# A change to a kernel

A Trainium2 kernel in raw Bass. Each change is traced through the code before it is run; then its result is given, and at the end why.

## The inputs

From the reference program:

~~~python
D_MODEL = 1024
BATCH = 1
SEQ = 512
DEPTH = 1
D_G = D_MODEL // 4
N_GROUPS = 5
D_MIX = N_GROUPS * D_G
N_SUB = 4
HEAD_DIM = D_G // N_SUB
CONV_A = 3
CONV_D = 31
CHUNK = 128
POOL_WINDOWS = (2, 4, 8, 16)
MEM_LEN = 256
LN_EPS = 1e-5
DEEPNORM_ALPHA = (2.0 * DEPTH) ** 0.25
DEEPNORM_BETA = (8.0 * DEPTH) ** -0.25
SPLIT_SIZES = (D_G, D_G, D_G, D_G, D_G, D_G, D_G, D_G, D_G, D_MIX)
D_IN = sum(SPLIT_SIZES)
SPLIT_OFFSETS = tuple(int(o) for o in np.cumsum(SPLIT_SIZES)[:-1])
DEPTH_2 = 2
N_MIXERS = 2
N_MLSTM = (DEPTH_2 + 1) // 2
N_HGRN = DEPTH_2 // 2
CHUNK_2 = 64
M_HEADS = 8
M_DV = D_MODEL // M_HEADS
M_DQK = M_DV // 2
M_QK = M_HEADS * M_DQK
M_V = M_HEADS * M_DV
M_PROJ = 2 * M_QK + 2 * M_V + 2 * M_HEADS
CONV_K = 4
IGATE_CAP = 15.0
HG_EXPAND = 128
HG_HEADS = D_MODEL // HG_EXPAND
HG_DK = HG_EXPAND
HG_DV = D_MODEL // HG_HEADS
HG_PROJ = 2 * HG_HEADS * HG_DK + 2 * D_MODEL
D_FF = 2816
N_EXPERTS = 8
TOP_K = 2
D_FF_EXPERT = D_FF // 2
EPS = 1e-6
NEG = -1e30
def setup_inputs(seed=0):
    out = dict(first_inputs(seed))
    for name, value in second_inputs(seed + 1).items():
        if name != "x":
            out[name + "_2"] = value
    return out
def setup_inputs(seed=0):
    import zlib
    import numpy as np
    out = dict(_drawn_inputs(seed))
    spreads = {}
    factors = {'mem': 3.363,
     'sg_ln_g': 8.0,
     'sg_ln_b': 8.0,
     'sg_b': 4.582,
     'pool_scale': 3.612,
     'cc_dw_b': 8.0,
     'cc_ln_g': 6.406,
     'cc_ln_b': 6.761,
     'w_kv': 3.581,
     'norm1_w_2': 5.624,
     'norm2_w_2': 3.582,
     'final_norm_w_2': 8.894,
     'm_i_bias_2': 8.0,
     'm_conv_b_2': 55.938,
     'm_norm_w_2': 8.0,
     'h_norm_w_2': 8.0}
    for name, (base, spread) in spreads.items():
        noise = np.random.default_rng([zlib.crc32(name.encode()), seed]).standard_normal(out[name].shape)
        drawn = base * np.exp(spread * noise) if base else spread * noise
        out[name] = __import__('jax').numpy.asarray(drawn.astype(out[name].dtype))
    for name, factor in factors.items():
        out[name] = (out[name] * factor).astype(out[name].dtype)
    return out
~~~

## The kernel

This version passes the check below. Parts that the changes do not touch are left out, as marked.

~~~python
from contextlib import ExitStack
import concourse.bass as bass
from concourse import mybir
F32 = mybir.dt.float32
U32 = mybir.dt.uint32
ALU = mybir.AluOpType
ACT = mybir.ActivationFunctionType
AX = mybir.AxisListType.X
P = 128
S = 512
ST = S // P
D = 1024
KD = D // P
# ... lines 14 to 16 left out
HEADS = 8
FF = 2816
FFE = FF // 2
KF = FF // P
KE = FFE // P
EXPERTS = 8
ALPHA = 2.0 ** 0.25
SLOTS = 8
# ... lines 25 to 38 stand in the diff
        out[name] = (at, at + n)
        at += n
    return out, at
PCOL, NPAR = columns(PARAMS)
CCOL, NCST = columns(CONSTS)
class Link:
    def __init__(self, sem):
        self.sem, self.n = sem, 0
    def on(self, eng):
        def step(ins):
            self.n += 1
            ins.then_inc(self.sem, 1)
            eng.wait_ge(self.sem, self.n)
            return ins
        return step
class Stream:
    def __init__(self):
        self.uses, self.last, self.done = [0] * SLOTS, [0] * SLOTS, 0
    def place(self, n, kt, dram):
        plan = Plan()
        plan.n, plan.kt, plan.dram = n, kt, dram
        plan.done = self.done
        plan.uses = list(self.uses)
# ... lines 62 to 69 left out
def rows(i, n):
    return slice(i * n, (i + 1) * n)
class Chip:
    def __init__(self, nc, ctx):
        self.nc, self.ctx = nc, ctx
        sb = self.sb
        self.X = sb("x_res", [P, KD, S])
        self.HN = sb("x_norm", [P, KD, S])
        self.A = sb("act", [P, 32, S])
        self.W = sb("work", [P, 18, S])
        self.ring = sb("ring", [P, SLOTS, SLOT])
# ... lines 81 to 83 left out
        self.ones256 = sb("ones256", [P, P])
        self.ones1024 = sb("ones1024", [P, P])
        self.ones = sb("ones", [P, P])
        self.lvl = sb("lvl", [P, 8, P], U32)
        self.sel = sb("sel", [HEADS, HEADS, P])
        self.sgw = sb("sgw", [P, 4, P])
        self.sgb = sb("sgb", [P, 2, P])
        self.plw = sb("plw", [P, 2, P])
        self.pw = sb("pw", [P, 2, DG])
        self.gw = sb("gw", [P, KD, 16])
        self.rw = sb("rw", [P, KD, EXPERTS])
# ... lines 95 to 100 stand in the diff
        self.evac = self.sem("blocks_out")
        self.vlink, self.alink, self.glink, self.plink = (Link(self.sem(n)) for n in
                                                          ("dve_step", "act_step", "pool_step", "pe_step"))
        self.norm_in, self.norm_mean, self.norm_cent, self.norm_sq, self.norm_var, self.norm_std = (
            self.sem(n) for n in ("norm_in", "norm_mean", "norm_centred", "norm_squared", "norm_var", "norm_std"))
        self.norms = self.means = self.waited = 0
        self.stored = self.sem("stored")
    def sb(self, name, shape, dt=F32):
        return self.ctx.enter_context(self.nc.sbuf_tensor("sb_" + name, shape, dt))
    def sem(self, name):
        return self.ctx.enter_context(self.nc.semaphore(name))
# ... lines 112 to 114 left out
    def c(self, name):
        a, b = CCOL[name]
        return self.cst[:, a:b]
def load_first(m, sp, plan):
    w = plan.kt * P
    for s in range(min(SLOTS, plan.n)):
        if plan.free[s]:
            sp.wait_ge(m.blocks_done, plan.free[s])
        sp.dma_start(m.ring[:, s, 0:w], plan.dram[s]).then_inc(m.loaded[s], 16)
def load_rest(m, sp, plan):
    w = plan.kt * P
    def load(b, s):
        sp.wait_ge(m.blocks_done, b + (plan.done + 1 - SLOTS))
        sp.dma_start(m.ring[:, s, 0:w], plan.dram[b]).then_inc(m.loaded[s], 16)
# ... lines 129 to 135 left out
def product(m, pe, plan, block, loop=True):
    def one(b, s, use):
        pe.wait_ge(m.loaded[s], use * 16 + 16 * (plan.uses[s] + 1))
        out = b + (plan.done + 1 - BANKS)
        if not isinstance(out, int) or out > 0:
            pe.wait_ge(m.evac, out)
        block(m.ps[:, s % BANKS, :], m.ring[:, s, :]).then_inc(m.blocks_done, 1)
# ... lines 143 to 164 left out
class Norm:
    def __init__(self, m, v, ones, sq, std, eps, centred, waits=True, bank=4):
# ... lines 167 to 170 left out
        self.v, self.ones, self.sq, self.std, self.eps, self.bank = v, ones, sq, std, eps, bank
        self.n = v.shape[1]
    def pe(self, m, pe):
        bank, nt = m.ps[:, self.bank, :], self.n
# ... lines 175 to 181 left out
        bank = m.ps[:, self.bank + 1, :]
# ... lines 183 to 185 left out
    def act(self, m, act):
# ... lines 187 to 192 left out
        m.nc.scalar.activation(self.std, m.ps[:, self.bank + 1, :], ACT.Sqrt, bias=self.eps).then_inc(m.norm_std, 1)
    def dve(self, m, dve):
# ... lines 195 to 199 left out
        m.vlink.on(dve)(m.nc.vector.reciprocal(self.std, self.std))
    def spread(self, n=None):
        return self.std.unsqueeze(1).broadcast_to([P, n or self.n, S])
def give(eng, ins, sem, count):
    ins.then_inc(sem, 1)
    eng.wait_ge(sem, count)
DA, DGT, XC, XA, BA, CA, V, U, Q, GATE = 0, 2, 4, 6, 8, 10, 12, 14, 16, 18
YA, YB, YC, YD, YE = 0, 2, 4, 6, 8
def stage_setup(m, a):
# ... lines 209 to 214 stand in the diff
        def _(sp):
            sp.dma_start(m.memT, a["memT"]).then_inc(m.s_mem, 16)
            load_first(m, sp, m.plans["kv"])
            sp.dma_start(m.X[:], a["xT"]).then_inc(m.s_x, 16)
        @block.scalar
        def _(act):
            for out, src in ((m.par[:], a["par"]), (m.cst[:], a["cst"]), (m.lvl[:], a["lvl"]), (m.sel[:], a["sel"]),
# ... lines 222 to 225 left out
                act.dma_start(out, src).then_inc(m.s_small, 16)
# ... lines 227 to 231 left out
            nc.scalar.activation(m.cond[:], m.p("c"), ACT.Silu).then_inc(m.alink.sem, 1)
            m.alink.n += 1
            act.wait_ge(m.alink.sem, m.alink.n)
        @block.vector
        def _(dve):
            step = m.vlink.on(dve)
            for t, v in ((m.ones128, 1 / P), (m.ones256, 1 / DG), (m.ones1024, 1 / D), (m.ones, 1.0)):
                step(nc.vector.memset(t[:], v))
        @block.gpsimd
        def _(pool):
# ... lines 242 to 247 stand in the diff
    m.kT, m.vm = A[:, 28, :].rearrange("p (j c) -> p j c", c=MEM), A[:, 29, :].rearrange("p (t c) -> p t c", c=DG)
    m.conv = W[:, 10:12, :]
    with nc.Block() as block:
        @block.sync
        def _(sp):
            load_first(m, sp, inn)
            load_rest(m, sp, inn)
            load_first(m, sp, out)
        @block.tensor
        def _(pe):
            pe.wait_ge(m.s_mem, 16)
            keys, values = by_features(m, m.memT, KD), by_tokens(m, m.memT, KD, 2)
            turn = iter((keys, keys, values, values))
            product(m, pe, kv, lambda bank, w: next(turn)(bank, w))
            pe.wait_ge(m.s_x, 16)
            product(m, pe, inn, by_features(m, m.X, KD))
        @block.scalar
        def _(act):
            step = m.alink.on(act)
            for b in range(4):
                act.wait_ge(m.blocks_done, kv.done + b + 1)
                if b < 2:
                    nc.scalar.activation(m.kT[:, b, :], m.ps[:, b, 0:MEM], ACT.Copy).then_inc(m.evac, 1)
                else:
                    nc.scalar.activation(m.vm[:, :, rows(b - 2, P)],
                                         m.ps[:, b, 0:2 * P].rearrange("p (t c) -> p t c", c=P),
                                         ACT.Copy).then_inc(m.evac, 1)
            for b in range(inn.n):
                act.wait_ge(m.blocks_done, inn.done + b + 1)
                how = (ACT.Sigmoid if DGT <= b < XC else ACT.Gelu_apprx_tanh if V <= b < Q else
                       ACT.Silu if b >= GATE else ACT.Copy)
                nc.scalar.activation(A[:, b, :], m.ps[:, b % BANKS, :], how).then_inc(m.evac, 1)
        @block.vector
        def _(dve):
            step = m.vlink.on(dve)
            ready = lambda tile: dve.wait_ge(m.evac, inn.done + tile)
# ... lines 284 to 320 left out
def stage_mix(m):
    nc, A, W, ps = m.nc, m.A, m.W, m.ps
    v, u, vT = A[:, V:V + 2, :], A[:, U:U + 2, :], A[:, 30:32, :].rearrange("p a (b c) -> p (a b) c", c=DG)
    y = lambda j: W[:, j:j + 2, :]
    gated = lambda j: A[:, GATE + j:GATE + j + 2, :]
# ... lines 326 to 331 left out
    (vn_ready, vt_ready, vt_out, mixed, mixed_used, conv_ready, conv_act, pw_done, pool_done, score, score_top, probs,
     probs_scaled, pt_ready, pt_out, pv_done, masked, y_out) = (m.sem("mix_" + n) for n in (
# ... lines 334 to 336 left out
    with nc.Block() as block:
        @block.gpsimd
        def _(pool):
            for h in range(4):
                last = nc.gpsimd.tensor_tensor(m.sgw[:, h, :], m.sgw[:, h, :], m.c("tri"), ALU.mult)
                give(pool, last, masked, h + 1)
        @block.tensor
        def _(pe):
# ... lines 345 to 359 left out
            last.then_inc(mixed, 1)
# ... lines 361 to 369 left out
            for h in range(4):
# ... lines 371 to 381 left out
                        last = nc.tensor.transpose(ps[:, 4 + k, rows(t, P)], prob[:, t, rows(k, P)], m.c("ident"))
                last.then_inc(pt_ready, 1)
                pe.wait_ge(pt_out, h + 1)
                if h == 0:
                    pe.wait_ge(y_out, 1)
# ... lines 387 to 415 left out
        def _(dve):
# ... lines 417 to 424 left out
            dve.wait_ge(mixed, 1)
# ... lines 426 to 457 left out
    nc, step = m.nc, m.vlink.on(dve)
# ... lines 459 to 462 left out
def stage_out(m):
# ... lines 464 to 466 left out
    with nc.Block() as block:
        @block.sync
        def _(sp):
            load_rest(m, sp, plan)
            load_first(m, sp, ada)
        @block.tensor
        def _(pe):
            product(m, pe, plan, by_features(m, m.W[:, 0:10, :], 10))
            norm.pe(m, pe)
        @block.vector
        def _(dve):
            for b in range(plan.n):
                dve.wait_ge(m.blocks_done, plan.done + b + 1)
                nc.vector.scalar_tensor_tensor(m.X[:, b, :], m.X[:, b, :], ALPHA, m.ps[:, b % BANKS, :], ALU.mult,
                                               ALU.add).then_inc(m.evac, 1)
            dve.wait_ge(m.evac, plan.done + plan.n)
            give(dve, nc.vector.memset(m.small[:, 0:1], 0.0), m.norm_in, norm.in_k)
            finish_norm_affine(m, dve, norm, lambda i: m.p("ln_g", i), lambda i: m.p("ln_b", i), m.X)
        @block.scalar
        def _(act):
            norm.act(m, act)
def stage_ada(m):
    nc, plan = m.nc, m.plans["ada"]
    with nc.Block() as block:
        @block.sync
        def _(sp):
            load_rest(m, sp, plan)
            load_first(m, sp, m.plans["m_in"])
        @block.tensor
        def _(pe):
            product(m, pe, plan, by_features(m, m.cond[:].unsqueeze(2), KD))
        @block.scalar
        def _(act):
            with act.Fori(0, plan.n // SLOTS) as i:
                for s in range(SLOTS):
                    act.wait_ge(m.blocks_done, i * SLOTS + (plan.done + s + 1))
                    nc.scalar.activation(m.mod[:, bass.ds(i * SLOTS + s, 1)], m.ps[:, s % BANKS, 0:1],
                                         ACT.Copy).then_inc(m.evac, 1)
        @block.vector
        def _(dve):
            step = m.vlink.on(dve)
            dve.wait_ge(m.evac, plan.done + plan.n)
            step(nc.vector.tensor_tensor(m.mod[:], m.mod[:], m.p("ada_b"), ALU.add))
            for layer in range(2):
                for half, w in ((0, "norm1"), (1, "norm2")):
                    at = layer * 48 + half * 24 + 8
                    step(nc.vector.tensor_scalar(m.mod[:, at:at + 8], m.mod[:, at:at + 8], 1.0, None, ALU.add))
                    step(nc.vector.tensor_tensor(m.mod[:, at:at + 8], m.mod[:, at:at + 8],
                                                 m.p(w, layer * 8, 8), ALU.mult))
# ... lines 516 to 519 left out
def gate_of(m, layer, half):
    return lambda i: m.mod[:, layer * 48 + half * 24 + 16 + i:layer * 48 + half * 24 + 17 + i]
def stage_modulate(m, layer, half):
    norm = Norm(m, m.X[:], m.ones1024[:], m.W[:, 0:8, :], m.W[:, 8, :], m.c("eps6"), False, waits=False)
    with m.nc.Block() as block:
        @block.tensor
        def _(pe):
            norm.pe(m, pe)
        @block.scalar
        def _(act):
            norm.act(m, act)
        @block.vector
        def _(dve):
            finish_norm_affine(m, dve, norm, scale_of(m, layer, half), shift_of(m, layer, half), m.HN)
def stage_m_project(m):
    nc, A, W, ps = m.nc, m.A, m.W, m.ps
# ... lines 536 to 539 left out
    gates, gate_in, gate_soft, f_ready, em_in, conv_in, c_ready, cT_ready = (m.sem("m_" + n) for n in (
        "gates", "gate_rows", "gate_funcs", "forget", "floor_in", "conv_in", "decay", "decay_turned"))
    with nc.Block() as block:
        @block.sync
        def _(sp):
            load_rest(m, sp, plan)
            load_first(m, sp, m.plans["m_out"])
# ... lines 547 to 582 left out
        def _(dve):
# ... lines 584 to 590 left out
            one = W[0:HEADS, 12, :]
# ... lines 592 to 614 left out
def stage_m_heads(m):
    nc, A, W, ps, g = m.nc, m.A, m.W, m.ps, m.g
    prob, den, sq = W[:, 0:4, :], W[:, 4, :], W[:, 5:6, :]
    dec = W[:, 6:10, :]
    spread, edge, decay, score, prob_ready, summed, h_out = (m.sem("mh_" + n) for n in (
# ... lines 620 to 622 left out
    with nc.Block() as block:
        @block.tensor
        def _(pe):
            for h in range(HEADS):
# ... lines 627 to 630 left out
                nc.tensor.matmul(ps[:, 7, :], m.sel[:, h, :], g["f"], start=True, stop=True).then_inc(spread, 1)
# ... lines 632 to 656 left out
        def _(dve):
            step = m.vlink.on(dve)
            for h in range(HEADS):
                dve.wait_ge(spread, h + 1)
# ... lines 661 to 683 left out
def stage_residual(m, name, act_in, kt, gate, nxt, halves=1):
    nc, plan = m.nc, m.plans[name]
    with nc.Block() as block:
        @block.sync
        def _(sp):
            load_rest(m, sp, plan)
            if nxt:
                load_first(m, sp, m.plans[nxt])
        @block.tensor
        def _(pe):
            parts = [by_features(m, act_in[:, h * kt:(h + 1) * kt, :], kt) for h in range(halves)]
            turn = iter(parts * plan.n)
            product(m, pe, plan, lambda bank, w: next(turn)(bank, w))
        @block.vector
        def _(dve):
            step = m.vlink.on(dve)
            for b in range(plan.n):
                dve.wait_ge(m.blocks_done, plan.done + b + 1)
                x = m.X[:, b // halves, :]
                nc.vector.scalar_tensor_tensor(x, m.ps[:, b % BANKS, :], gate(b // halves), x, ALU.mult,
                                               ALU.add).then_inc(m.evac, 1)
                if halves > 1:
                    dve.wait_ge(m.evac, plan.done + b + 1)
def stage_ffn(m):
    nc, A, W, ps = m.nc, m.A, m.W, m.ps
    plan = m.plans["ffn_up"]
    silu, = (m.sem("ffn_silu"),)
    pairs = SLOTS // 2
    with nc.Block() as block:
        @block.sync
        def _(sp):
            load_rest(m, sp, plan)
            load_first(m, sp, m.plans["ffn_down"])
        @block.tensor
        def _(pe):
            product(m, pe, plan, by_features(m, m.HN, KD))
        turns, rest = divmod(plan.n // 2, pairs)
        @block.scalar
        def _(act):
            def one(j, s):
                act.wait_ge(m.blocks_done, j * 2 + (plan.done + 1))
                out = j * 2 + (plan.done - 2)
                act.wait_ge(m.evac, out)
                nc.scalar.activation(W[:, s % 2, :], ps[:, 2 * s % BANKS, :], ACT.Silu).then_inc(silu, 1)
# ... lines 728 to 733 left out
        def _(dve):
            def one(j, s):
                dve.wait_ge(silu, j + 1)
                dve.wait_ge(m.blocks_done, j * 2 + (plan.done + 2))
                out = A[:, bass.ds(j, 1), :] if not isinstance(j, int) else A[:, j:j + 1, :]
                nc.vector.tensor_tensor(out, W[:, s % 2:s % 2 + 1, :], ps[:, (2 * s + 1) % BANKS:(2 * s + 1) % BANKS + 1, :],
                                        ALU.mult).then_inc(m.evac, 2)
# ... lines 741 to 749 left out
def stage_h_project(m):
    nc, A, W, ps = m.nc, m.A, m.W, m.ps
    plan = m.plans["h_in"]
    lb, oml, ex = m.small[:, 16:24], m.small[:, 24:32], m.small[:, 32:40]
    lb_in, lb_exp, both, log_in, log_out = (m.sem("h_" + n) for n in ("lb_in", "lb_exp", "sigmoids", "log_in", "logs"))
    with nc.Block() as block:
        @block.sync
        def _(sp):
            load_rest(m, sp, plan)
            load_first(m, sp, m.plans["h_out"])
        @block.tensor
        def _(pe):
            parts = by_features(m, m.HN, KD), by_tokens(m, m.HN, KD, ST)
            turn = iter([parts[0]] * 16 + [parts[1]] * 8 + [parts[0]] * 8)
            product(m, pe, plan, lambda bank, w: next(turn)(bank, w), loop=False)
        @block.scalar
        def _(act):
# ... lines 767 to 769 left out
            for b in range(plan.n):
                act.wait_ge(m.blocks_done, plan.done + b + 1)
                bank = ps[:, b % BANKS, :]
                if 8 <= b < 16:
                    nc.scalar.activation(W[:, b - 8, :], bank, ACT.Sigmoid, scale=-1.0).then_inc(both, 1)
                    nc.scalar.activation(A[:, b, :], bank, ACT.Sigmoid).then_inc(m.evac, 1)
                else:
                    nc.scalar.activation(A[:, b, :], bank, ACT.Copy if 16 <= b < 24 else ACT.Silu).then_inc(m.evac, 1)
# ... lines 778 to 783 left out
        def _(dve):
# ... lines 785 to 798 left out
            for h in range(HEADS):
                dve.wait_ge(m.evac, plan.done + 8 + h + 1)
                dve.wait_ge(both, h + 1)
# ... lines 802 to 810 left out
def stage_h_heads(m):
    nc, A, W, ps, H = m.nc, m.A, m.W, m.ps, m.HN
    t_ready, e_ready, q_ready, k_ready, level_done, level_out, edge_in, cross_in, cross_done, cross_out, head_in, \
        head_done, h_out = (m.sem("hh_" + n) for n in (
# ... lines 815 to 818 left out
    eq, ek, q1, k1, k0 = W[:, 14, :], W[:, 15, :], W[:, 16, :], W[:, 17, :], W[:, 8, 0:P]
    norms = [Norm(m, A[:, h:h + 1, :], m.ones128[:], H[:, 6:7, :], H[:, 7, :], m.c("eps6"), False, bank=4)
             for h in range(HEADS)]
    with nc.Block() as block:
# ... lines 823 to 879 left out
        def _(pool):
            for h in range(HEADS):
                for j in range(1, LEVELS):
                    n = h * 7 + j
                    pool.wait_ge(e_ready, n)
                    if n > 2:
                        pool.wait_ge(level_done, h * LEVELS + j - 1 if j > 2 else h * LEVELS)
                    give(pool, nc.gpsimd.tensor_tensor(H[:, 4 + j % 2, :], W[:, h, :], H[:, j % 2, :], ALU.mult),
                         k_ready, n)
        @block.vector
        def _(dve):
# ... lines 891 to 902 left out
            for h in range(HEADS):
# ... lines 904 to 907 left out
                for j in range(1, LEVELS):
# ... lines 909 to 917 left out
                    if j == 1:
# ... lines 919 to 923 left out
                        give(dve, nc.vector.tensor_scalar(k0, k1[:, 0:P], eq[:, 2 * P - 1:2 * P], None, ALU.mult),
# ... lines 925 to 928 left out
                norms[h].dve(m, dve)
                step(nc.vector.scalar_tensor_tensor(q, q, m.p("h_norm", h), norms[h].std, ALU.mult, ALU.mult))
                step(nc.vector.tensor_tensor(q, q, A[:, 24 + h, :], ALU.mult))
def stage_route(m):
    nc, A, W, ps = m.nc, m.A, m.W, m.ps
# ... lines 934 to 945 stand in the diff
            for t in range(ST):
                for k in range(KD):
# ... lines 948 to 969 stand in the diff
            dve.wait_ge(scored, 1)
            step(nc.vector.tensor_copy(logits, ps[:, 4, 0:ST * EXPERTS].rearrange("p (t e) -> p t e", e=EXPERTS)))
# ... lines 972 to 993 stand in the diff
    total = up + down
# ... lines 995 to 1053 stand in the diff
    ready = m.sem("out_ready")
    with nc.Block() as block:
        @block.tensor
        def _(pe):
            norm.pe(m, pe)
        @block.scalar
        def _(act):
            norm.act(m, act)
        @block.vector
        def _(dve):
            norm.dve(m, dve)
            for i in range(KD):
                nc.vector.scalar_tensor_tensor(m.HN[:, i, :], m.X[:, i, :], m.p("final", i), norm.std, ALU.mult,
                                               ALU.mult).then_inc(ready, 1)
        @block.sync
        def _(sp):
            for i in range(KD):
                sp.wait_ge(ready, i + 1)
                sp.dma_start(a["out"][:, i, :], m.HN[:, i, :]).then_inc(m.stored, 16)
            sp.wait_ge(m.stored, 16 * KD)
def program(nc, a, upto=99):
    with ExitStack() as ctx:
# ... lines 1076 to 1086 left out
        stage_residual(m, "m_out", m.A[:, 8:16, :], KD, gate_of(m, 0, 0), "ffn_up")
        stage_modulate(m, 0, 1)
        stage_ffn(m)
        stage_residual(m, "ffn_down", m.A, KE, gate_of(m, 0, 1), "h_in", halves=2)
        stage_modulate(m, 1, 0)
        stage_h_project(m)
        stage_h_heads(m)
        stage_residual(m, "h_out", m.A[:, 0:8, :], KD, gate_of(m, 1, 0), None)
# ... lines 1095 to 1100 stand in the diff
                @block.sync
                def _(sp):
                    sp.dma_start(a["dbg"][:, 0:8], m.X[:]).then_inc(m.stored, 16)
                    sp.dma_start(a["dbg"][:, 8:40], m.A[:]).then_inc(m.stored, 16)
                    sp.dma_start(a["dbg"][:, 40:58], m.W[:]).then_inc(m.stored, 16)
                    sp.dma_start(a["dbg"][:, 58, 0:96], m.mod[:]).then_inc(m.stored, 16)
                    sp.wait_ge(m.stored, 64 + 16 * KD)
def by_tile(np, v):
    return v.reshape(-1, P).T
def weight_blocks(np, w):
    k, n = w.shape
    return w.reshape(k // P, P, n // P, P).transpose(2, 1, 0, 3).reshape(n // P, P, k)
def lay_out(np, i):
# ... lines 1114 to 1116 left out
    row = lambda v: np.pad(v.reshape(HEADS, 1), ((0, P - HEADS), (0, 0)))
# ... lines 1118 to 1122 left out
               "lb": i["h_lb_logits_2"], "h_norm": i["h_norm_w_2"]}
    out["par"] = np.concatenate([by_tile(np, vectors[n]) if n in vectors else
                                 row(i["m_i_bias_2"] if n == "mi_b" else i["m_f_bias_2"]) for n, _ in PARAMS], 1)
    s, t = np.arange(P)[:, None], np.arange(P)[None, :]
    win = np.array([[2, 4], [8, 16]])[:, :, None].repeat(64, 2).reshape(2, P).T
    consts = {"ident": s == t, "tri": s <= t, "neg": np.where(s > t, -BIG, 0.0),
# ... lines 1129 to 1135 stand in the diff
    out["sel"] = np.repeat(np.eye(HEADS)[:, :, None], P, 2)
    out["sgw"] = i["sg_w"][0].transpose(2, 0, 1)
    out["sgb"] = i["sg_b"][0]
    out["plw"] = i["pool_w"][0]
    tiles = lambda w: w.reshape(-1, P, w.shape[1]).transpose(1, 0, 2)
    out["pw"] = tiles(i["cc_pw_w"][0])
    out["rw"] = tiles(i["moe_router_2"][0])
    m_in, up = i["m_w_in_2"][0], 2 * HEADS
    out["gw"] = tiles(m_in[:, -up:])
    order = [12, 13, 14, 15, 10, 11, 0, 1, 2, 3, 4, 5, 8, 9, 6, 7, 16, 17] + list(range(18, 28))
    out["w_in"] = weight_blocks(np, i["w_in"][0])[order]
# ... lines 1147 to 1155 left out
    down = i["ffn_w_down_2"][0].reshape(2, KE, P, KD, P).transpose(3, 0, 2, 1, 4)
# ... lines 1157 to 1160 left out
def kernel(**inputs):
# ... lines 1162 to 1171 left out
    got = r.results[0]["out"]
    return np.ascontiguousarray(got.transpose(2, 1, 0)).reshape(1, S, D)
~~~

## The check

Each version is built for the chip and then run in the instruction-level simulator with its race detector on. The run must end, and the outputs must be finite and agree with the reference within bounds. A version can fail by a data race, a semaphore race, a deadlock, NaN or inf, wrong values, a read of memory that it has not written, or a refusal by the build. The simulator fills memory that was never written with NaN and refuses most reads of bytes that still belong to an earlier tile. The race detector takes semaphore waits and drains, with what follows from them, as order. Queue order serves between TensorE's matmuls and transposes, except in the row-tile case below; on another engine it does not order a compute instruction's write after an earlier compute instruction's read, whatever the distance. It also counts as data races, when nothing orders them, two engines on one PSUM bank and 32-partition quadrant, reads included; two matmuls from different row tiles of one tiling mode into one bank and quadrant; and two Pool instructions in which different Q7 cores both read or both write the same 16 partitions, the cores being counted from each operand's start partition. A wait on an engine's compute instruction covers its earlier compute instructions. Most reads of SBUF or PSUM bytes last written under another tensor's name are refused, padding included.

## Change 1, to the kernel above

~~~diff
--- before.py
+++ after.py
@@ -25,14 +25,18 @@
 SLOT = 11 * P
 BANKS = 4
 BIG = 1e30
+CAP = 192
+PASSES = -(-S // CAP)
+TAIL = CAP - P
+ROWS = EXPERTS * CAP
 PARAMS = [("conv_a", TAPS_A * 2), ("sg_g", 2), ("sg_b", 2), ("pool_s", 2), ("dw_w", TAPS_D * 2), ("dw_b", 2),
           ("cc_g", 2), ("cc_b", 2), ("ln_g", 8), ("ln_b", 8), ("c", 8), ("ada_b", 96), ("norm1", 16),
           ("norm2", 16), ("final", 8), ("m_conv_w", TAPS_M * 8), ("m_conv_b", 8), ("m_norm", 8),
           ("lb", 8), ("h_norm", 8), ("mi_b", 1), ("mf_b", 1)]
 CONSTS = [("ident", P), ("tri", P), ("neg", P), ("restart", S), ("pinv", 32), ("pwin", 2), ("eps5", 1),
-          ("eps6", 1), ("iota", EXPERTS), ("one", 1)]
+          ("eps6", 1), ("iota", EXPERTS), ("one", 1), ("before", P), ("first_row", EXPERTS), ("tok_id", ST)]
 STREAM = [("kv", 4, KD), ("in", 28, KD), ("out", 8, 10), ("ada", 96, KD), ("m_in", 24, KD), ("m_out", 8, KD),
-          ("ffn_up", 2 * KF, KD), ("ffn_down", 16, KE), ("h_in", 32, KD), ("h_out", 8, KD), ("moe", 30, KE)]
+          ("ffn_up", 2 * KF, KD), ("ffn_down", 16, KE), ("h_in", 32, KD), ("h_out", 8, KD)]
 def columns(table):
     at, out = 0, {}
     for name, n in table:
@@ -95,6 +99,13 @@
         self.mod = sb("mod", [P, 96])
         self.cond = sb("cond", [P, KD])
         self.small = sb("small", [P, 64])
+        self.table = sb("table", [P, 3 * ST + 2 * EXPERTS + 1], U32)
+        self.zero = sb("zero", [EXPERTS, PASSES * CAP], U32)
+        self.w12 = sb("w12", [P, 2 * ST])
+        dram = lambda n, shape, dt=F32: nc.dram_tensor(n, shape, dt, kind="Internal").ap()
+        self.d_tokens = dram("tokens_of_expert", (PASSES * ROWS, 1), U32)
+        self.d_rows = dram("normed_rows", (S, D))
+        self.d_result = dram("expert_rows", (PASSES * ROWS, D))
         self.ps = ctx.enter_context(nc.psum_tensor("banks", [P, 8, S], F32))
         self.loaded = [self.sem(f"slot{s}_loaded") for s in range(SLOTS)]
         self.blocks_done = self.sem("blocks_done")
@@ -209,6 +220,7 @@
     nc = m.nc
     m.s_small, m.s_x, m.s_mem, m.s_gel, m.s_const = (m.sem(n) for n in ("small_loaded", "x_loaded", "mem_loaded",
                                                                         "table_loaded", "consts_set"))
+    m.s_zero = m.sem("table_cleared")
     m.memT = m.W[:, 14:18, :].rearrange("p a (b c) -> p (a b) c", c=MEM)
     with nc.Block() as block:
         @block.sync
@@ -242,6 +254,9 @@
             step = m.glink.on(pool)
             for lo, j in ((0, 64), (64, 0)):
                 step(nc.gpsimd.memset(m.plw[lo:lo + 64, :, j:j + 64], 0.0))
+            step(nc.gpsimd.memset(m.zero[:], 0))
+            pool.dma_start(m.d_tokens.rearrange("(e r) o -> e (r o)", e=EXPERTS), m.zero[:]).then_inc(m.s_zero, 16)
+            pool.wait_ge(m.s_zero, 16)
 def stage_project(m):
     nc, A, W = m.nc, m.A, m.W
     kv, inn, out = m.plans["kv"], m.plans["in"], m.plans["out"]
@@ -934,12 +949,15 @@
     tok = lambda i: W[:, i, 0:ST * EXPERTS].rearrange("p (t e) -> p t e", e=EXPERTS)
     col = lambda i: m.small[:, rows(i, ST)]
     wide = lambda c: c.unsqueeze(2).broadcast_to([P, ST, EXPERTS])
-    iota = m.c("iota").unsqueeze(1).broadcast_to([P, ST, EXPERTS])
-    logits, l2, eq, one1, one2 = (tok(i) for i in range(5))
-    top1, top2, at, w1, w2 = (col(i) for i in range(5))
-    gT = W[0:EXPERTS, 6, :]
-    scored, exp_in, exp_out, gate_in, gate_t, gate_rows, spread, spread_out = (m.sem("r_" + n) for n in (
-        "logits", "exp_in", "exp", "gates", "gates_turned", "gate_rows", "spread", "spread_out"))
+    over = lambda n: m.c(n).unsqueeze(1).broadcast_to([P, ST, EXPERTS])
+    logits, l2, eq, one1, one2, both, place = (tok(i) for i in range(7))
+    top1, top2, at, slot1, slot2 = (col(i) for i in range(5))
+    most = m.small[:, 20:21]
+    w1, w2 = m.w12[:, 0:ST], m.w12[:, ST:2 * ST]
+    turned = W[:, 8:16, :].rearrange("p (t a) c -> p t (a c)", t=ST)
+    scored, exp_in, exp_out, chosen, placed, tables, scattered, row_ready, row_out, row_stored = (
+        m.sem("r_" + n) for n in ("logits", "exp_in", "exp", "chosen", "ranks", "tables", "scattered", "row_turned",
+                                  "row_out", "row_stored"))
     with nc.Block() as block:
         @block.tensor
         def _(pe):
@@ -948,22 +966,41 @@
                     last = nc.tensor.matmul(ps[:, 4, rows(t, EXPERTS)], m.HN[:, k, rows(t, P)], m.rw[:, k, :],
                                             start=(k == 0), stop=(k == KD - 1))
             last.then_inc(scored, 1)
-            pe.wait_ge(gate_in, 1)
             for t in range(ST):
-                last = nc.tensor.transpose(ps[0:EXPERTS, 5, rows(t, P)], one1[:, t, :], m.c("ident"))
-            last.then_inc(gate_t, 1)
-            pe.wait_ge(gate_rows, 1)
-            for e in range(EXPERTS):
-                if e >= 2:
-                    pe.wait_ge(spread_out, e - 1)
-                nc.tensor.matmul(ps[:, 6 + e % 2, :], m.sel[:, e, :], gT, start=True, stop=True).then_inc(spread, 1)
+                if t >= 2:
+                    pe.wait_ge(row_out, t - 1)
+                for k in range(KD):
+                    last = nc.tensor.transpose(ps[:, 2 * (t % 2) + k // 4, rows(k % 4, P)], m.HN[:, k, rows(t, P)],
+                                               m.c("ident"))
+                last.then_inc(row_ready, 1)
+            pe.wait_ge(chosen, 1)
+            for t in range(ST):
+                for s in range(t + 1):
+                    nc.tensor.matmul(ps[:, 5, rows(t, EXPERTS)], m.c("before") if s == t else m.ones[:],
+                                     both[:, s, :], start=(s == 0), stop=(s == t))
+            for s in range(ST):
+                last = nc.tensor.matmul(ps[:, 5, rows(ST, EXPERTS)], m.ones[:], both[:, s, :], start=(s == 0),
+                                        stop=(s == ST - 1))
+            last.then_inc(placed, 1)
         @block.scalar
         def _(act):
+            for t in range(ST):
+                act.wait_ge(row_ready, t + 1)
+                give(act, nc.scalar.activation(turned[:, t, :].rearrange("p (a c) -> p a c", c=S),
+                                               ps[:, 2 * (t % 2):2 * (t % 2) + 2, :], ACT.Copy), row_out, t + 1)
+                act.dma_start(m.d_rows[rows(t, P), :], turned[:, t, :]).then_inc(row_stored, 16)
             act.wait_ge(exp_in, 1)
             give(act, nc.scalar.activation(w2, w2, ACT.Exp), exp_out, 1)
-            for e in range(EXPERTS):
-                act.wait_ge(spread, e + 1)
-                give(act, nc.scalar.activation(A[:, e, :], ps[:, 6 + e % 2, :], ACT.Copy), spread_out, e + 1)
+            act.wait_ge(row_stored, 16 * ST)
+        @block.gpsimd
+        def _(pool):
+            pool.wait_ge(tables, 1)
+            for j in range(2):
+                for t in range(ST):
+                    nc.gpsimd.indirect_dma_start(
+                        m.d_tokens, bass.IndirectOffsetOnAxis(ap=m.table[:, j * ST + t:j * ST + t + 1], axis=0),
+                        m.table[:, 2 * ST + t:2 * ST + t + 1], None).then_inc(scattered, 16)
+            pool.wait_ge(scattered, 16 * 2 * ST)
         @block.vector
         def _(dve):
             step = m.vlink.on(dve)
@@ -972,22 +1009,32 @@
             def best(l, top, one):
                 step(nc.vector.tensor_reduce(top, l, AX, ALU.max))
                 step(nc.vector.tensor_tensor(eq, l, wide(top), ALU.is_equal))
-                step(nc.vector.tensor_tensor(eq, eq, iota, ALU.mult))
+                step(nc.vector.tensor_tensor(eq, eq, over("iota"), ALU.mult))
                 step(nc.vector.tensor_reduce(at, eq, AX, ALU.min))
-                step(nc.vector.tensor_tensor(one, iota, wide(at), ALU.is_equal))
+                step(nc.vector.tensor_tensor(one, over("iota"), wide(at), ALU.is_equal))
             best(logits, top1, one1)
             step(nc.vector.scalar_tensor_tensor(l2, one1, -BIG, logits, ALU.mult, ALU.add))
             best(l2, top2, one2)
+            give(dve, nc.vector.tensor_tensor(both, one1, one2, ALU.add), chosen, 1)
             give(dve, nc.vector.tensor_tensor(w2, top2, top1, ALU.subtract), exp_in, 1)
             dve.wait_ge(exp_out, 1)
             step(nc.vector.tensor_scalar(w1, w2, 1.0, None, ALU.add))
             step(nc.vector.reciprocal(w1, w1))
             step(nc.vector.tensor_tensor(w2, w2, w1, ALU.mult))
-            step(nc.vector.tensor_tensor(one1, one1, wide(w1), ALU.mult))
-            step(nc.vector.tensor_tensor(one2, one2, wide(w2), ALU.mult))
-            give(dve, nc.vector.tensor_tensor(one1, one1, one2, ALU.add), gate_in, 1)
-            dve.wait_ge(gate_t, 1)
-            give(dve, nc.vector.tensor_copy(gT, ps[0:EXPERTS, 5, :]), gate_rows, 1)
+            dve.wait_ge(placed, 1)
+            ranks = ps[:, 5, 0:(ST + 1) * EXPERTS].rearrange("p (t e) -> p t e", e=EXPERTS)
+            step(nc.vector.tensor_tensor(place, ranks[:, 0:ST, :], over("first_row"), ALU.add))
+            for n in range(1, PASSES):
+                step(nc.vector.tensor_scalar(eq, ranks[:, 0:ST, :], float(n * CAP), float(ROWS - CAP), ALU.is_ge,
+                                             ALU.mult))
+                step(nc.vector.tensor_tensor(place, place, eq, ALU.add))
+            for one, slot in ((one1, slot1), (one2, slot2)):
+                step(nc.vector.tensor_tensor(one, one, place, ALU.mult))
+                step(nc.vector.tensor_reduce(slot, one, AX, ALU.add))
+            step(nc.vector.tensor_reduce(most, ranks[:, ST, :], AX, ALU.max))
+            step(nc.vector.tensor_copy(m.table[:, 3 * ST + 2 * EXPERTS:], most))
+            step(nc.vector.tensor_copy(m.table[:, 2 * ST:3 * ST], m.c("tok_id")))
+            give(dve, nc.vector.tensor_copy(m.table[:, 0:2 * ST], m.small[:, 3 * ST:5 * ST]), tables, 1)
 def stage_experts(m, a):
     nc, A, W, ps = m.nc, m.A, m.W, m.ps
     up, down = 2 * KE, KD
@@ -995,59 +1042,189 @@
     done = m.stream.done
     used = [len(range(s, total, SLOTS)) for s in range(SLOTS)]
     uses = list(m.stream.uses)
-    silu, gated, hidden = m.sem("e_silu"), m.sem("e_gated"), m.sem("e_hidden")
-    gate2 = gate_of(m, 1, 1)
-    with nc.Block() as block:
+    per_pass = EXPERTS * total
+    rows_of = lambda i: m.table[:, 3 * ST + i * EXPERTS:3 * ST + (i + 1) * EXPERTS]
+    most = m.table[0:1, 3 * ST + 2 * EXPERTS:3 * ST + 2 * EXPERTS + 1]
+    tokens = m.d_tokens.rearrange("(p e r) o -> p r (e o)", e=EXPERTS, r=CAP)
+    order = m.sem("e_order")
+    BUFS = 4
+    got = [(W[:, 4 * i:4 * i + 2, :].rearrange("p a c -> p (a c)"),
+            W[0:TAIL, 4 * i + 2:4 * i + 4, :].rearrange("p a c -> p (a c)")) for i in range(BUFS)]
+    three = lambda t: t.rearrange("p a c -> p (a c)").rearrange("p (k c) -> p k c", c=CAP)
+    flat = A[:].rearrange("p a c -> p (a c)")
+    hid = flat[:, 24 * S:24 * S + KE * CAP].rearrange("p (k c) -> p k c", c=CAP)
+    yT = three(A[:, 29:32, :])
+    silu_t = [W[:, 16 + i, 0:CAP] for i in range(2)]
+    out_rows = [m.HN[:, 0:2, :], m.HN[0:TAIL, 2:4, :]]
+    idx_in, got_in, turned, turned_out, silu, hidden, y_out, y_turned, y_rows, y_stored, gathers = (
+        m.sem("e_" + n) for n in ("rows_in", "gathered", "turned", "turned_out", "silu", "hidden", "y", "y_turned",
+                                  "y_rows", "y_stored", "pass_done"))
+    got_sem = [m.sem(f"e_gathered{i}") for i in range(BUFS)]
+    def passes(eng, body):
+        body(0)
+        n = eng.value_load(most, min_val=0, max_val=S)
+        with eng.If(n > CAP):
+            with eng.Fori(1, PASSES) as p:
+                body(p)
+    with nc.Block() as block:
+        @block.gpsimd
+        def _(pool):
+            def body(p):
+                if not isinstance(p, int):
+                    pool.wait_ge(y_stored, p * (32 * EXPERTS) + 16)
+                pool.dma_start(rows_of(0), tokens[p, 0:P, :],
+                               allow_slow_non_contiguous=True).then_inc(idx_in, 16)
+                pool.dma_start(rows_of(1)[0:TAIL, :], tokens[p, P:CAP, :],
+                               allow_slow_non_contiguous=True).then_inc(idx_in, 16)
+                pool.wait_ge(idx_in, p * 32 + 32)
+                pool.sem_inc(order, 1)
+                for e in range(EXPERTS):
+                    if e >= BUFS:
+                        pool.wait_ge(turned, p * EXPERTS + (e - BUFS + 1))
+                        pool.sem_inc(order, 1)
+                    for i, n in ((0, P), (1, TAIL)):
+                        nc.gpsimd.indirect_dma_start(
+                            got[e % BUFS][i], None, m.d_rows,
+                            bass.IndirectOffsetOnAxis(ap=rows_of(i)[0:n, e:e + 1], axis=0)
+                        ).then_inc(got_sem[e % BUFS], 16)
+            passes(pool, body)
         @block.sync
         def _(sp):
-            with sp.Fori(0, EXPERTS) as e:
-                for b in range(total):
-                    s = b % SLOTS
-                    prev = b - SLOTS if b >= SLOTS else (used[s] - 1) * SLOTS + s - total
-                    sp.wait_ge(m.blocks_done, e * total + (done + prev + 1))
-                    src = a["w_moe_up"][e * up + b] if b < up else a["w_moe_down"][e * down + (b - up)]
-                    w = D if b < up else FFE
-                    sp.dma_start(m.ring[:, s, 0:w], src).then_inc(m.loaded[s], 16)
-        @block.tensor
-        def _(pe):
-            with pe.Fori(0, EXPERTS) as e:
-                for b in range(total):
-                    s = b % SLOTS
-                    pe.wait_ge(m.loaded[s], e * (16 * used[s]) + 16 * (uses[s] + b // SLOTS + 1))
-                    prev = b - BANKS if b >= BANKS else max(range(b, total, BANKS)) - total
-                    pe.wait_ge(m.evac, e * total + (done + prev + 1))
-                    kt, act = (KD, m.HN) if b < up else (KE, A[:, 8:8 + KE, :])
-                    if b == up:
-                        pe.wait_ge(hidden, e * KE + KE)
-                    for k in range(kt):
-                        last = nc.tensor.matmul(ps[:, b % BANKS, :], m.ring[:, s, rows(k, P)], act[:, k, :],
-                                                start=(k == 0), stop=(k == kt - 1))
-                    last.then_inc(m.blocks_done, 1)
+            def body(p):
+                with sp.Fori(0, EXPERTS) as e:
+                    for b in range(total):
+                        s = b % SLOTS
+                        prev = b - SLOTS if b >= SLOTS else (used[s] - 1) * SLOTS + s - total
+                        sp.wait_ge(m.blocks_done, p * per_pass + e * total + (done + prev + 1))
+                        src = a["w_moe_up"][e * up + b] if b < up else a["w_moe_down"][e * down + (b - up)]
+                        w = D if b < up else FFE
+                        sp.dma_start(m.ring[:, s, 0:w], src).then_inc(m.loaded[s], 16)
+            passes(sp, body)
+        @block.tensor
+        def _(pe):
+            def body(p):
+                for e in range(EXPERTS):
+                    pe.wait_ge(got_sem[e % BUFS], p * (32 * (EXPERTS // BUFS)) + 32 * (e // BUFS + 1))
+                    if not isinstance(p, int) or e:
+                        pe.wait_ge(turned_out, p * EXPERTS + e)
+                    for k in range(KD):
+                        bank, col = 4 + k // 2, (k % 2) * CAP
+                        nc.tensor.transpose(ps[:, bank, col:col + P], got[e % BUFS][0][:, rows(k, P)], m.c("ident"))
+                        last = nc.tensor.transpose(ps[:, bank, col + P:col + CAP], got[e % BUFS][1][:, rows(k, P)],
+                                                   m.c("ident")[0:TAIL, 0:TAIL])
+                    last.then_inc(turned, 1)
+                pe.wait_ge(turned_out, p * EXPERTS + EXPERTS)
+                pe.sem_inc(order, 1)
+                with pe.Fori(0, EXPERTS) as e:
+                    for b in range(total):
+                        s = b % SLOTS
+                        pe.wait_ge(m.loaded[s], p * (16 * used[s] * EXPERTS) + e * (16 * used[s]) +
+                                   16 * (uses[s] + b // SLOTS + 1))
+                        prev = b - BANKS if b >= BANKS else max(range(b, total, BANKS)) - total
+                        pe.wait_ge(m.evac, p * per_pass + e * total + (done + prev + 1))
+                        kt = KD if b < up else KE
+                        if b == up:
+                            pe.wait_ge(hidden, p * (KE * EXPERTS) + e * KE + KE)
+                        for k in range(kt):
+                            act = flat[:, bass.ds(e * (3 * S) + k * CAP, CAP)] if b < up else hid[:, k, :]
+                            last = nc.tensor.matmul(ps[:, b % BANKS, 0:CAP], m.ring[:, s, rows(k, P)], act,
+                                                    start=(k == 0), stop=(k == kt - 1))
+                        last.then_inc(m.blocks_done, 1)
+                    pe.wait_ge(m.evac, p * per_pass + e * total + (done + total))
+                    pe.wait_ge(turned_out, p * EXPERTS + EXPERTS)
+                    pe.wait_ge(y_rows, p * EXPERTS + e + 1)
+                    for k in range(KD):
+                        nc.tensor.transpose(ps[:, 4 + k // 4, rows(k % 4, P)], yT[:, k, 0:P], m.c("ident"))
+                        last = nc.tensor.transpose(ps[0:TAIL, 6 + k // 4, rows(k % 4, P)], yT[:, k, P:CAP],
+                                                   m.c("ident"))
+                    last.then_inc(y_turned, 1)
+            passes(pe, body)
         @block.scalar
         def _(act):
-            with act.Fori(0, EXPERTS) as e:
-                for j in range(KE):
-                    act.wait_ge(m.blocks_done, e * total + (done + 2 * j + 1))
-                    act.wait_ge(m.evac, e * total + (done + 2 * (j - 1) if j > 1 else done + 2 * (j - 1 + KE) - total))
-                    nc.scalar.activation(W[:, j % 2, :], ps[:, 2 * j % BANKS, :], ACT.Silu).then_inc(silu, 1)
-        @block.vector
-        def _(dve):
-            with dve.Fori(0, EXPERTS) as e:
-                for j in range(KE):
-                    dve.wait_ge(silu, e * KE + (j + 1))
-                    dve.wait_ge(m.blocks_done, e * total + (done + 2 * j + 2))
-                    t = W[:, 2 + j % 2, :]
-                    nc.vector.tensor_tensor(t, W[:, j % 2, :], ps[:, (2 * j + 1) % BANKS, :],
-                                            ALU.mult).then_inc(m.evac, 2)
-                    dve.wait_ge(m.evac, e * total + (done + 2 * j + 2))
-                    nc.vector.tensor_tensor(A[:, 8 + j:9 + j, :], t.unsqueeze(1), A[:, bass.ds(e, 1), :],
-                                            ALU.mult).then_inc(hidden, 1)
-                for d in range(KD):
-                    b = up + d
-                    dve.wait_ge(m.blocks_done, e * total + (done + b + 1))
-                    nc.vector.scalar_tensor_tensor(m.X[:, d, :], ps[:, b % BANKS, :], gate2(d), m.X[:, d, :],
-                                                   ALU.mult, ALU.add).then_inc(m.evac, 1)
-                dve.wait_ge(m.evac, e * total + (done + total))
+            def body(p):
+                for e in range(EXPERTS):
+                    act.wait_ge(turned, p * EXPERTS + (e + 1))
+                    give(act, nc.scalar.activation(
+                        flat[:, 3 * S * e:3 * S * (e + 1)].rearrange("p (b c) -> p b c", c=2 * CAP),
+                        ps[:, 4:8, 0:2 * CAP], ACT.Copy), turned_out, p * EXPERTS + (e + 1))
+                with act.Fori(0, EXPERTS) as e:
+                    base = p * per_pass + e * total
+                    for j in range(KE):
+                        act.wait_ge(m.blocks_done, base + (done + 2 * j + 1))
+                        act.wait_ge(m.evac, base + (done + 2 * (j - 1) if j > 1 else done + 2 * (j - 1 + KE) - total))
+                        nc.scalar.activation(silu_t[j % 2], ps[:, 2 * j % BANKS, 0:CAP], ACT.Silu).then_inc(silu, 1)
+                    for d in range(down):
+                        b = up + d
+                        act.wait_ge(m.blocks_done, base + (done + b + 1))
+                        nc.scalar.activation(yT[:, d, :], ps[:, b % BANKS, 0:CAP], ACT.Copy).then_inc(m.evac, 1)
+                    act.wait_ge(y_turned, p * EXPERTS + e + 1)
+                    act.wait_ge(y_stored, p * (32 * EXPERTS) + e * 32 + 16)
+                    nc.scalar.activation(out_rows[0], ps[:, 4:6, :], ACT.Copy).then_inc(y_out, 1)
+                    nc.scalar.activation(out_rows[1], ps[0:TAIL, 6:8, :], ACT.Copy).then_inc(y_rows, 1)
+                    act.wait_ge(y_out, p * EXPERTS + e + 1)
+                    act.wait_ge(y_rows, p * EXPERTS + e + 2)
+                    row = p * (EXPERTS * CAP) + e * CAP
+                    for i, n, at in ((0, P, 0), (1, TAIL, P)):
+                        act.dma_start(m.d_result[bass.ds(row + at, n), :],
+                                      out_rows[i].rearrange("p a c -> p (a c)")).then_inc(y_stored, 16)
+                act.wait_ge(y_stored, p * (32 * EXPERTS) + (32 * EXPERTS + 16))
+            act.sem_inc(y_rows, 1)
+            act.sem_inc(y_stored, 16)
+            passes(act, body)
+        @block.vector
+        def _(dve):
+            def body(p):
+                with dve.Fori(0, EXPERTS) as e:
+                    base = p * per_pass + e * total
+                    for j in range(KE):
+                        dve.wait_ge(silu, p * (KE * EXPERTS) + e * KE + (j + 1))
+                        dve.wait_ge(m.blocks_done, base + (done + 2 * j + 2))
+                        nc.vector.tensor_tensor(hid[:, j, :], silu_t[j % 2], ps[:, (2 * j + 1) % BANKS, 0:CAP],
+                                                ALU.mult).then_inc(m.evac, 2)
+                        dve.wait_ge(m.evac, base + (done + 2 * j + 2))
+                        dve.sem_inc(hidden, 1)
+            passes(dve, body)
+def stage_combine(m):
+    nc, A, W, ps = m.nc, m.A, m.W, m.ps
+    gate2 = gate_of(m, 1, 1)
+    row = lambda i: A[:, 2 * i:2 * i + 2, :].rearrange("p a c -> p (a c)")
+    gathered, mixed, turned = [m.sem(f"c_gathered{t}") for t in range(ST)], m.sem("c_mixed"), m.sem("c_turned")
+    with nc.Block() as block:
+        @block.gpsimd
+        def _(pool):
+            def gather(table):
+                for t in range(ST):
+                    for j in range(2):
+                        nc.gpsimd.indirect_dma_start(
+                            row(2 * t + j), None, table,
+                            bass.IndirectOffsetOnAxis(ap=m.table[:, j * ST + t:j * ST + t + 1], axis=0)
+                        ).then_inc(gathered[t], 16)
+            most = m.table[0:1, 3 * ST + 2 * EXPERTS:3 * ST + 2 * EXPERTS + 1]
+            n = pool.value_load(most, min_val=0, max_val=S)
+            with pool.If(n > CAP):
+                gather(m.d_result)
+            with pool.If(n <= CAP):
+                gather(m.d_result[0:ROWS, :])
+        @block.vector
+        def _(dve):
+            step = m.vlink.on(dve)
+            for t in range(ST):
+                dve.wait_ge(gathered[t], 32)
+                a1, a2 = row(2 * t), row(2 * t + 1)
+                step(nc.vector.tensor_scalar(a1, a1, m.w12[:, t:t + 1], None, ALU.mult))
+                give(dve, nc.vector.scalar_tensor_tensor(a1, a2, m.w12[:, ST + t:ST + t + 1], a1, ALU.mult, ALU.add),
+                     mixed, t + 1)
+            dve.wait_ge(turned, 1)
+            for k in range(KD):
+                step(nc.vector.scalar_tensor_tensor(m.X[:, k, :], ps[:, k, :], gate2(k), m.X[:, k, :], ALU.mult,
+                                                    ALU.add))
+        @block.tensor
+        def _(pe):
+            for t in range(ST):
+                pe.wait_ge(mixed, t + 1)
+                for k in range(KD):
+                    last = nc.tensor.transpose(ps[:, k, rows(t, P)], row(2 * t)[:, rows(k, P)], m.c("ident"))
+            last.then_inc(turned, 1)
 def stage_final(m, a):
     nc = m.nc
     norm = Norm(m, m.X[:], m.ones1024[:], m.W[:, 0:8, :], m.W[:, 8, :], m.c("eps6"), False, waits=False)
@@ -1095,6 +1272,7 @@
         stage_modulate(m, 1, 1)
         stage_route(m)
         stage_experts(m, a)
+        stage_combine(m)
         stage_final(m, a)
         if "dbg" in a:
             with nc.Block() as block:
@@ -1129,7 +1307,9 @@
               "restart": np.broadcast_to(np.arange(S) % P != 0, (P, S)),
               "pinv": (1.0 / np.minimum(np.arange(16)[None, None, :] + 1, win[:, :, None])).reshape(P, 32),
               "pwin": 1.0 / win, "eps5": np.full((P, 1), 1e-5), "eps6": np.full((P, 1), 1e-6),
-              "iota": np.broadcast_to(np.arange(EXPERTS) - EXPERTS, (P, EXPERTS)), "one": np.ones((P, 1))}
+              "iota": np.broadcast_to(np.arange(EXPERTS) - EXPERTS, (P, EXPERTS)), "one": np.ones((P, 1)),
+              "before": s < t, "first_row": np.broadcast_to(np.arange(EXPERTS) * CAP, (P, EXPERTS)),
+              "tok_id": s + P * np.arange(ST)[None, :]}
     out["cst"] = np.concatenate([consts[n].astype(np.float32) for n, _ in CONSTS], 1)
     lvl = [(s // (2 * b) == t // (2 * b)) & (s % (2 * b) < b) & (t % (2 * b) >= b) for b in (1, 2, 4, 8, 16, 32, 64)]
     out["lvl"] = np.ascontiguousarray(np.stack([s == t] + lvl, 1).astype(np.uint32))
~~~

### Trace

1. Hunks in order.
- Constants: CAP=192, PASSES=3, TAIL=64, ROWS=1536; three CONSTS added, "moe" dropped from STREAM.
- Chip: SBUF `table` [128,29] U32, `zero` [8,576] U32, `w12` [128,8]; DRAM `d_tokens` (4608,1), `d_rows` (512,1024), `d_result` (4608,1024).
- Setup: semaphore `s_zero`, Pool memset and a DMA clearing `d_tokens`.
- Route: rank matmuls in bank 5, row transposes in banks 0-3, Pool scatters, table columns.
- Experts: gathers into W, transposes in banks 4-7, 192-column products in banks 0-3, rows stored to `d_result`, extra passes under `If`.
- Combine: gathers into A 0-15, mix, transposes into all 8 banks, X updated.
- Program call and host constants.

2. Space. The four large tensors and X take 16+16+64+36+44 KiB = 180224 bytes. Ones 2048, lvl 4096, sel 4096, sgw 2048, sgb 1024, plw 1024, pw 2048, gw 512, rw 256, par 306*4=1224, cst (941+140)*4=4324, mod/cond/small 672, table 116, zero 2304, w12 32 give 25824. Together that is 206048 bytes per partition, against about 212992 usable by the Trainium skill's SBUF figures. Lines 81-83 are left out, and par, cst and ones128 are assumed to be what stands there.

3. Is "moe" read somewhere unseen? `stage_experts` uses `m.stream.done` and `w_moe_up`/`w_moe_down`, never `m.plans["moe"]`. The loop over STREAM lies in left-out lines, so that point stays open.

4. Setup clear. `step(nc.gpsimd.memset(m.zero[:], 0))` waits on its own link before the DMA, and the source [8,576] matches "(e r) o -> e (r o)" with r=576. `pool.wait_ge(m.s_zero, 16)` closes it, so all 4608 entries hold token 0.

5. Route rows. For t=0 PE fills banks 0,1; t=1 fills 2,3; t=2 waits `row_out` ≥ 1, t=3 waits ≥ 2. ACT copies two banks into `turned[:, t, :]` (W 8-15), waits its own `row_out`, then issues the DMA. DVE tiles lie in W 0-6, apart from these. `act.wait_ge(row_stored, 16 * ST)` ends it with all 64 counted.

6. Ranks. Does a `start` on one column group of bank 5 ruin an earlier group? Groups run one after another; t=0 is one matmul, t=3 is four, then the totals. The Trainium skill's PSUM page says `first_mm` clears bits and leaves data, and no finished group is accumulated into again. `before` is s<t, so out[t,e] counts earlier tokens of the tile, and `m.ones` adds whole earlier tiles. Correct exclusive ranks follow.

7. Place. Rank 5 of expert 2 gives 384+5. Rank 200 gives 384+200+1344 = 1928 = 1536+384+8, which is pass 1, row 8. Rank 400 adds 2688, pass 2, row 16. The largest row is below 4608. Products with one-hots and a sum give `slot1`, `slot2` at small 12-19, copied as `m.small[:, 3*ST:5*ST]`; `most` is small 20, apart. DVE overwrites `one1` and `one2` only, while PE reads `both`; each read of bank 5 follows `placed`.

8. Scatter. Eight indirect DMAs read table columns after `tables` and write distinct rows, since a token's two experts differ and ranks are unique. Do the concurrent DMAs race? By actual addresses they are disjoint; whether the detector counts the whole of `d_tokens` the Trainium skill does not say. `pool.wait_ge(scattered, 256/2)`, that is 128, counts all eight.

9. Expert gathers. Index loads write table 12-27; `most` is column 28, untouched. `idx_in` ≥ 32 covers both loads. Expert 0 uses W 0-3, expert 3 W 12-15, with silu tiles W 16-17. Expert 4 waits `turned` ≥ 1, expert 7 waits ≥ 4, so each buffer has been read. Each `got_sem` climbs 32 per use, twice a pass; PE waits 32, 64, then 64p+32, and only one pair of DMAs is in flight per semaphore. `d_rows` is wholly written.

10. Transposes in. k=7 lands in bank 7 columns 192-383; the TAIL input is 64 partitions with a 64×64 identity. All start at partition 0, hence no different row tile. ACT copies [128,4,384] into flat 1536e; feature k sits at 192k. Expert 1 waits `turned_out` ≥ 1, so the banks are free. Expert 7 ends at 12288; hid runs 12288-14400; yT starts at 14848. No overlap.

11. Products, `e`=0: PE block 0 waits evac done-1, block 4 waits done+1. Pair j: ACT reads bank 2j%4, DVE reads the odd bank and adds 2 to evac after `silu`, so evac covers both readers. ACT at j=2 waits done+2, meaning pair 0 is finished. At j=0 of expert 1 the wait is base+done-10, only pair 9 of the previous expert, yet the slot's last reader is pair 10. Is that a race? ACT has already waited `y_turned`, which follows PE's `hidden` ≥ 11, which follows DVE's evac wait for pair 10. Ordered.

12. Do DVE and ACT increments of `evac` mix? ACT's down increments follow `blocks_done` of block 22, which PE issues after `hidden`; by then evac is base+done+22. DVE's next increments follow ACT's next `silu`. Every threshold therefore has one meaning.

13. Output. PE waits evac base+done+30, so yT is complete, and `y_rows` ≥ e+1: 1 comes from `act.sem_inc(y_rows, 1)`, 2 from expert 0's second copy, which follows the first on ACT. Banks 4-5 hold 128 rows, banks 6-7 64 rows. ACT waits `y_stored` 16, 48, ..., 240 before rewriting HN, so both earlier DMAs have ended; the final 272 drains all. yT for the next expert is written after `y_turned`. Nothing reads HN for its old data in this stage.

14. Later passes. Pool waits `y_stored` ≥ 272 for p=1, which transitively covers all PE, ACT and gather work of pass 0; PE's pass-1 transposes follow those gathers. SP's and PE's counts step by 240 and by 16*used*8. All engines read the same `most`, so they agree on the branch. `hidden` steps by 88, matching 11*8.

15. Ring waits: block 0 of expert 1 waits blocks_done 30+done-6+1, which is block 24's completion, slot 0's last user. Loaded slot 0 waits 64e+16(uses+1). Widths 1024 and 1408 fit SLOT.

16. Combine. With n ≤ 192 the gather view is `m.d_result[0:ROWS, :]`, all written in pass 0; otherwise three passes wrote all 4608 rows. Each `gathered[t]` gets two DMAs, wait 32. DVE scales and adds w1 and w2, `mixed` t+1; PE writes bank k column block t; DVE reads banks only after `turned`. X gets gate2 times the sum, equal by linearity to weighting the hidden rows.

17. Semaphores: roughly 115 appear in print, below the 256 on the core, of which some are reserved. `order`, `got_in` and `gathers` are never waited on, which is harmless.

18. Weighing. No wait, address or bank fails on the printed lines. The riskiest new access is ACT's j=0 rewrite of `silu_t[0]`, closed by `act.wait_ge(y_turned, p * EXPERTS + e + 1)`. Left over are the unseen STREAM loop and how the eight scatters are judged; if anything fails, those would be met first, as a build error or a DRAM race. The forecast is a pass.

Verdict before the run: it passes the check (chance of passing: 77 in 100).

### Result

The version passed the check.

## Why change 1 passed

A near version was refused by the build:

~~~text
ValueError: Your last dimension for tokens_of_expert ap.ap=[[1, 128], [576, 8]] isn't contiguous! This results in O(n) DMAs for 1 element each. Fix or silence with `dma_start(..., allow_slow_non_contiguous=True)` or `with nc.allow_non_contiguous_dma(reason=...)`, which add [1, 1] padding
  line 1065, in stage_experts: @block.gpsimd
  line 1081, in _: passes(pool, body)
  line 1059, in passes: body(0)
  line 1070, in body: pool.dma_start(rows_of(0), tokens[bass.ds(p * CAP, P), :]).then_inc(idx_in, 16)
~~~

From that version to this one (the hunks that bear on the fault; 9 others are left out):

~~~diff
--- before.py
+++ after.py
@@ -1042,5 +1046,6 @@
     rows_of = lambda i: m.table[:, 3 * ST + i * EXPERTS:3 * ST + (i + 1) * EXPERTS]
     most = m.table[0:1, 3 * ST + 2 * EXPERTS:3 * ST + 2 * EXPERTS + 1]
-    tokens = m.d_tokens.rearrange("(e r) o -> r (e o)", r=ROWS)
+    tokens = m.d_tokens.rearrange("(p e r) o -> p r (e o)", e=EXPERTS, r=CAP)
+    order = m.sem("e_order")
     BUFS = 4
     got = [(W[:, 4 * i:4 * i + 2, :].rearrange("p a c -> p (a c)"),
@@ -1067,11 +1072,15 @@
             def body(p):
                 if not isinstance(p, int):
-                    pool.wait_ge(y_stored, p * (32 * EXPERTS))
-                pool.dma_start(rows_of(0), tokens[bass.ds(p * CAP, P), :]).then_inc(idx_in, 16)
-                pool.dma_start(rows_of(1)[0:TAIL, :], tokens[bass.ds(p * CAP + P, TAIL), :]).then_inc(idx_in, 16)
+                    pool.wait_ge(y_stored, p * (32 * EXPERTS) + 16)
+                pool.dma_start(rows_of(0), tokens[p, 0:P, :],
+                               allow_slow_non_contiguous=True).then_inc(idx_in, 16)
+                pool.dma_start(rows_of(1)[0:TAIL, :], tokens[p, P:CAP, :],
+                               allow_slow_non_contiguous=True).then_inc(idx_in, 16)
                 pool.wait_ge(idx_in, p * 32 + 32)
+                pool.sem_inc(order, 1)
                 for e in range(EXPERTS):
                     if e >= BUFS:
                         pool.wait_ge(turned, p * EXPERTS + (e - BUFS + 1))
+                        pool.sem_inc(order, 1)
                     for i, n in ((0, P), (1, TAIL)):
                         nc.gpsimd.indirect_dma_start(
~~~

The place most exposed to a build refusal is Pool's index load. `tokens = m.d_tokens.rearrange("(p e r) o -> p r (e o)", e=EXPERTS, r=CAP)` leaves a last dimension that steps `CAP` = 192 elements between experts, 8 of them, so every element is its own run. The Trainium skill's DMA page says such a last dimension lowers to one descriptor per element. The build refuses it unless silenced, and that rule comes from the message. `allow_slow_non_contiguous=True` on both `pool.dma_start` calls silences it.

The near version's pattern, `[[1, 128], [576, 8]]`, has the same fault with step 576. The new rearrangement lowers the step to 192 but does not make it contiguous, so the flag is what decides. Together the two loads of the passing version move (128 + 64) * 8 = 1536 elements a pass.

The near build stopped at its first index load. None of its differing lines was simulated: the printed hunks show the row layout of `tokens`, the extra 16 in the `y_stored` wait and the `order` increments, and 9 further hunks are left out. In the passing version the waits, addresses and banks also hold: `act.wait_ge(y_turned, p * EXPERTS + e + 1)` orders the reuse of `silu_t[0]`, and `pool.wait_ge(y_stored, p * (32 * EXPERTS) + 16)` holds a later pass's loads.

On a chip. No chip run of this version is shown, and a pass in the simulator leaves that open.

The trace in hindsight. The forecast was right. Steps 11 to 14 carried it, closing the reuse of `silu_t`, `out_rows` and the passes. Step 9 covered the index loads but only their columns and `idx_in`; the strided last dimension and its flag, where the near version failed, were never examined.

Step 7 is false in "DVE overwrites `one1` and `one2` only, while PE reads `both`". While PE may read `both`, DVE writes `w1` and `w2`; `one1` and `one2` change only after `placed`, beside `place`, `eq`, the slots, `most` and `m.table`. None is `both`, so the conclusion stands.

Steps 2 and 3 rested on left-out lines, and step 17's "roughly 115" is an estimate. The pass settles the missing "moe" plan and the eight scatters for this check.

To carry over. When a change to a raw Bass kernel adds a `dma_start` through a rearranged DRAM view, work out the step of its last dimension: if it is not contiguous, this builder refuses it unless the call carries `allow_slow_non_contiguous=True` or the named context.
